# A change to a kernel

A Trainium2 kernel in Tile for eight cores. Each change is traced through the code before it is run; then its result is given, and at the end why.

## The inputs

From the reference program:

~~~python
D_MODEL = 1024
BATCH = 1
SEQ = 1024
DEPTH = 2
N_MIXERS = 2
CHUNK = 64
NORM_EPS = 1e-6
L2_EPS = 1e-6
GLA_HEADS = 4
GLA_KEY = D_MODEL // 2
GLA_VAL = D_MODEL
GLA_DK = GLA_KEY // GLA_HEADS
GLA_DV = GLA_VAL // GLA_HEADS
GLA_RANK = 16
GLA_TAU = 16.0
GLA_IN = 2 * GLA_KEY + 2 * GLA_VAL + GLA_RANK
GDN_HEAD_DIM = 128
GDN_QK_HEADS = D_MODEL // GDN_HEAD_DIM
GDN_V_HEADS = 2 * GDN_QK_HEADS
GDN_KEY = GDN_QK_HEADS * GDN_HEAD_DIM
GDN_VAL = GDN_V_HEADS * GDN_HEAD_DIM
GDN_CONV = 4
GDN_CONV_CH = 2 * GDN_KEY + GDN_VAL
GDN_IN = GDN_CONV_CH + GDN_VAL + 2 * GDN_V_HEADS
D_FF = -(-8 * D_MODEL // (3 * 256)) * 256
kernel_name = 'gla_gated_deltanet_interleaved_hybrid'
_drawn_inputs = setup_float32
def setup_float32(seed: int = 0) -> dict:
    key = jax.random.key(0)
    ks = jax.random.split(key, 20)
    f32 = jnp.float32
    n_gla = (DEPTH + 1) // 2
    n_gdn = DEPTH // 2
    def dense(k, shape, fan_in):
        return jax.random.normal(k, shape, f32) * fan_in ** -0.5
    def gain(k, shape):
        return 1.0 + 0.01 * jax.random.normal(k, shape, f32)
    x = jax.random.normal(ks[0], (BATCH, SEQ, D_MODEL), f32)
    gla_w_in = dense(ks[1], (n_gla, D_MODEL, GLA_IN), D_MODEL)
    gla_w_gate_up = dense(ks[2], (n_gla, GLA_RANK, GLA_KEY), GLA_RANK)
    gla_b_gate = 0.1 * jax.random.normal(ks[3], (n_gla, GLA_KEY), f32)
    gla_norm_w = gain(ks[4], (n_gla, GLA_DV))
    gla_w_out = dense(ks[5], (n_gla, GLA_VAL, D_MODEL), GLA_VAL)
    gdn_w_in = dense(ks[6], (n_gdn, D_MODEL, GDN_IN), D_MODEL)
    gdn_conv_w = dense(ks[7], (n_gdn, GDN_CONV, GDN_CONV_CH), GDN_CONV)
    gdn_a_log = jnp.log(jax.random.uniform(ks[8], (n_gdn, GDN_V_HEADS), f32, 1.0, 16.0))
    dt = jnp.exp(jax.random.uniform(ks[9], (n_gdn, GDN_V_HEADS), f32,
                                    math.log(1e-3), math.log(1e-1)))
    gdn_dt_bias = dt + jnp.log(-jnp.expm1(-dt))
    gdn_norm_w = gain(ks[10], (n_gdn, GDN_HEAD_DIM))
    gdn_w_out = dense(ks[11], (n_gdn, GDN_VAL, D_MODEL), GDN_VAL)
    mix_norm_w = gain(ks[12], (DEPTH, D_MODEL))
    ffn_norm_w = gain(ks[13], (DEPTH, D_MODEL))
    ffn_w_gate_up = dense(ks[14], (DEPTH, D_MODEL, 2 * D_FF), D_MODEL)
    ffn_w_down = dense(ks[15], (DEPTH, D_FF, D_MODEL), D_FF)
    final_norm_w = gain(ks[16], (D_MODEL,))
    return {
        'x': x,
        'gla_w_in': gla_w_in, 'gla_w_gate_up': gla_w_gate_up, 'gla_b_gate': gla_b_gate,
        'gla_norm_w': gla_norm_w, 'gla_w_out': gla_w_out,
        'gdn_w_in': gdn_w_in, 'gdn_conv_w': gdn_conv_w, 'gdn_a_log': gdn_a_log,
        'gdn_dt_bias': gdn_dt_bias, 'gdn_norm_w': gdn_norm_w, 'gdn_w_out': gdn_w_out,
        'mix_norm_w': mix_norm_w, 'ffn_norm_w': ffn_norm_w,
        'ffn_w_gate_up': ffn_w_gate_up, 'ffn_w_down': ffn_w_down,
        'final_norm_w': final_norm_w,
    }
def setup_float32(seed=0):
    import zlib
    import numpy as np
    out = dict(_drawn_inputs(seed))
    spreads = {}
    factors = {'gla_norm_w': 26.989,
     'gdn_norm_w': 63.866,
     'mix_norm_w': 3.57,
     'ffn_norm_w': 19.03,
     'final_norm_w': 32.664}
    for name, (base, spread) in spreads.items():
        noise = np.random.default_rng([zlib.crc32(name.encode()), seed]).standard_normal(out[name].shape)
        drawn = base * np.exp(spread * noise) if base else spread * noise
        out[name] = __import__('jax').numpy.asarray(drawn.astype(out[name].dtype))
    for name, factor in factors.items():
        out[name] = (out[name] * factor).astype(out[name].dtype)
    return out
def setup_inputs():
    return {k: jnp.asarray(v).astype(jnp.bfloat16) for k, v in setup_float32(0).items()}
~~~

## The kernel

This version passes the check below. Parts that the changes do not touch are left out, as marked.

~~~python
from contextlib import ExitStack
import concourse.bass as bass
import concourse.tile as tile
from concourse import mybir
BF = mybir.dt.bfloat16
F32 = mybir.dt.float32
AF = mybir.ActivationFunctionType
OP = mybir.AluOpType
AX = mybir.AxisListType
GROUPS = [list(range(8))]
EPS = 1e-6
NEG = -30000.0
# ... lines 13 to 16 left out
def kernel(tc, ins, outs):
    nc = tc.nc
    out = outs[0]
    PE, V, A, P, SP = nc.tensor, nc.vector, nc.scalar, nc.gpsimd, nc.sync
    pid = nc.partition_id()
    def dbg(name, ap, shape, dt):
        if name in DBG:
            d = nc.dram_tensor("dbg_" + name, shape, dt)
            SP.dma_start(out=d[:], in_=ap)
    def after(inst, on):
        if on is not None:
            tc.add_manual_dep(inst.ins, on.ins.name, mybir.DependencyInfo(
                mybir.DependencyClass.Sync, mybir.DependencyReason.DATA), reason="load order")
    with ExitStack() as st:
        cst = st.enter_context(tc.sbuf_pool(name="cst", bufs=1))
        wp = st.enter_context(tc.sbuf_pool(name="wp", bufs=1))
        act = st.enter_context(tc.sbuf_pool(name="act", bufs=1))
        tmp = st.enter_context(tc.sbuf_pool(name="tmp", bufs=2))
        gst = st.enter_context(ExitStack())
        tmg = gst.enter_context(tc.sbuf_pool(name="tmg", bufs=2))
        ps = st.enter_context(tc.psum_pool(name="ps", bufs=8))
        def psf(name):
            return ps.tile([128, 512], F32, tag="ps", name=name)
# ... lines 40 to 46 stand in the diff
        V.memset(u16[:, 4095:4096], 0.0)
        def wview(name, lo):
            return ins[name][0, :, lo].rearrange("(k p) n -> p k n", p=128)
        def load_rows(dst, src, kt, on=None, step=2):
# ... lines 51 to 102 stand in the diff
                n = 128 if j < 2 else 96
# ... lines 104 to 110 stand in the diff
        V.memset(onesb[:], 1.0)
        zrow = cst.tile([1, 512], BF, name="zrow")
        V.memset(zrow[:], 0.0)
        half = cst.tile([128, 16], F32, name="half")
# ... lines 115 to 119 left out
        ident = cst.tile([128, 128], BF, name="ident")
# ... lines 121 to 123 left out
        up = cst.tile([128, 128], BF, name="up")
# ... lines 125 to 130 left out
        def rsqrt(dst, src, mul, n):
            t = tmp.tile([128, n], F32, name="rsq", tag="rsq", bufs=4)
            V.tensor_scalar(t[:], src, mul, EPS, op0=OP.mult, op1=OP.add)
            P.tensor_tensor(out=dst, in0=t[:], in1=half[:, 0:n], op=OP.pow)
        def rs_rows(dst, rs, n, name):
            pp = psf(name)
            for c in range(n):
                dg = tmp.tile([128, 128], F32, name="dg", tag="dg")
                V.tensor_scalar(dg[:], identf[:], rs[:, c:c + 1], None, op0=OP.mult)
                PE.matmul(pp[:, c * 128:c * 128 + 128], lhsT=ones[:], rhs=dg[:], start=True, stop=True)
            A.activation(dst, pp[:, 0:n * 128], AF.Copy)
        cps = psb("cps")
# ... lines 143 to 189 stand in the diff
            V.tensor_scalar(lm[:, s], gt[:], cols[:, 8:9], 0.0, op0=OP.add, op1=OP.min)
            A.activation(le[:, s], le[:, s], AF.Exp, scale=-1.0)
            A.activation(le[:, s], le[:, s], AF.Ln, bias=1.0)
# ... lines 193 to 209 stand in the diff
        state = {}
        state["f"] = act.tile([128, 128], F32, name="Sf", tag="Sf", bufs=2)
        state["b"] = act.tile([128, 128], BF, name="Sb", tag="Sb", bufs=2)
        V.memset(state["f"][:], 0.0)
        V.memset(state["b"][:], 0.0)
        def gla_prep(hf):
            c0 = hf * 4
            s = slice(c0 * 128, c0 * 128 + 512)
            d = {}
            Gh = G[:, c0:c0 + 4, :]
            k4 = kf[:, s].rearrange("p (c f) -> p c f", c=4)
            A.activation(ac[:, c0:c0 + 4], G[:, c0:c0 + 4, 127], AF.Exp, scale=sc)
# ... lines 222 to 228 stand in the diff
            d["k"] = []
            for I in range(4):
# ... lines 231 to 248 stand in the diff
            kp = psb("kp")
            for c in range(4):
                PE.transpose(kp[:, c * 128:c * 128 + 128], kdT[:, c, :], ident[:])
            d["kd"] = tmg.tile([128, 4, 128], BF, name="kd", bufs=1)
            A.activation(d["kd"][:].rearrange("p c f -> p (c f)"), kp[:, 0:512], AF.Copy)
            return d
        def gla_scan(hf, d):
            c0 = hf * 4
            sp = psf("sp")
            PE.matmul(sp[:], lhsT=zrow[:, 0:128], rhs=zrow[:], start=True, stop=True)
            for I in range(4):
                n = 32 * (I + 1)
                for c in range(4):
                    cs = slice(c * 128 + 32 * I, c * 128 + 32 * I + 32)
                    PE.matmul(sp[0:n, cs], lhsT=d["k"][I][:, c, :], rhs=d["q1"][:, cs], start=False, stop=True, skip_group_check=True)
            sT = tmg.tile([128, 4, 128], BF, name="sT")
            V.tensor_tensor(sT[:], sp[:].rearrange("p (c f) -> p c f", c=4), up[:].unsqueeze(1).to_broadcast([128, 4, 128]), op=OP.mult)
            op_ = psf("op")
            kv = psf("kv")
            for c in range(4):
                PE.matmul(kv[:, c * 128:c * 128 + 128], lhsT=d["kd"][:, c, :], rhs=vt[:, c0 + c, :], start=True, stop=True)
            for c in range(4):
                os = op_[:, c * 128:c * 128 + 128]
                PE.matmul(os, lhsT=sT[:, c, :], rhs=vt[:, c0 + c, :], start=True, stop=False)
                PE.matmul(os, lhsT=d["qg"][:, c * 128:c * 128 + 128], rhs=state["b"][:], start=False, stop=True)
                if c0 + c < 7:
                    Sf2 = act.tile([128, 128], F32, name="Sf", tag="Sf", bufs=2)
                    V.scalar_tensor_tensor(Sf2[:], state["f"][:], ac[:, c0 + c:c0 + c + 1], kv[:, c * 128:c * 128 + 128], op0=OP.mult, op1=OP.add)
                    Sb2 = act.tile([128, 128], BF, name="Sb", tag="Sb", bufs=2)
                    A.activation(Sb2[:], Sf2[:], AF.Copy)
                    state["f"], state["b"] = Sf2, Sb2
            for c in range(4):
# ... lines 281 to 321 stand in the diff
            tp = psb("tp2")
            for k in range(n):
                PE.transpose(tp[:, k * 128:k * 128 + 128], y[:, (b + k) * 128:(b + k) * 128 + 128], ident[:])
            dst = yT[:, b:b + n, :].rearrange("p k f -> p (k f)")
            if eng is A:
# ... lines 327 to 340 stand in the diff
                for k in range(4):
                    PE.transpose(tp[:, k * 128:k * 128 + 128], hw[:, k * 128:k * 128 + 128], ident[:])
                V.tensor_copy(hT[:, nh * 4:nh * 4 + 4, :].rearrange("p k f -> p (k f)"), tp[:, 0:512])
                cc.remote_dma_broadcast_einops(hall[:, nh].rearrange("p r k f -> p r (k f)"), hT[:, nh * 4:nh * 4 + 4, :].rearrange("p k f -> p (k f)"),
                                               remote_sem=cc.sems[nh], repeat="R p f -> S p R f")
                cc.wait_inc(cc.sems[nh], 16, acquire=[hall[:, nh]])
                sq = tmp.tile([128, 512], BF, name="sq2", tag="sq")
                A.activation(sq[:], h[:, s], AF.Square, accum_out=ss[:, nh:nh + 1])
            sst = tmp.tile([128, 1], F32, name="nst", tag="nst")
# ... lines 350 to 363 stand in the diff
            def f(nh):
                pp = psf("po")
                for k in range(kt):
                    PE.matmul(pp[:], lhsT=yT[:, k, :], rhs=w(k, nh), start=k == 0, stop=k == kt - 1)
                return pp
            return f
        hall, rsB = new_hall()
        with ag(hall, rsB) as cc:
# ... lines 372 to 383 left out
            yT = act.tile([128, 8, 128], BF, name="yT", tag="c4a")
            transposed(y, yT, 0, 4, A)
            transposed(y, yT, 4, 4, V)
            h1, hT, rs = stage_out(proj_half(yT, 8, lambda k, nh: wgo[:, k, nh * 512:nh * 512 + 512]), xown, f0w, cc, hall, rsB, "h1")
        dbg("h1", h1[:], [128, 1024], F32)
# ... lines 389 to 409 stand in the diff
                    if j == 0:
                        for hf in range(2):
                            tiles[hf] = (psf("gate"), psf("upp"))
                        for kh in range(2):
                            for hf in range(2):
                                for g in range(2):
                                    mms(tiles[hf][g], n, 352 * g + j * 128, hf, range(kh * 4, kh * 4 + 4))
                        gate_loads(firsts[0])
                    for hf in range(2):
                        if j > 0:
                            tiles[hf] = (psf("gate"), psf("upp"))
                            for g in range(2):
                                mms(tiles[hf][g], n, 352 * g + j * 128, hf, range(8))
                        finish(j, n, hf, *tiles[hf])
                    cc.remote_dma_broadcast_einops(ar[0:n, 3 + j], ar[0:n, j], remote_sem=cc.sems[j], rearrange="R p S f -> S p R f")
                    cc.wait_inc(cc.sems[j], 16, acquire=[ar[0:n, 3 + j]])
            return ar
        def ffn_down(ar, wd):
            pss = [psf("pd0"), psf("pd1")]
            def mm(j, nh):
                n = 128 if j < 2 else 96
                for r in range(8):
                    PE.matmul(pss[nh][:], lhsT=ar[0:n, 3 + j, r, :], rhs=wd[j][0:n, r, nh * 512:nh * 512 + 512],
                              start=j == 0 and r == 0, stop=j == 2 and r == 7)
            def f(nh):
                if nh == 0:
                    for j in range(2):
                        mm(j, 0)
                        mm(j, 1)
                mm(2, nh)
                return pss[nh]
            return f
        wz, wdo = [], []
        def load_A(lst, name, src, on=None):
            w = wp.tile([128, 8, 1024], BF, name=name, tag="wA", bufs=2)
            load_rows(w, src, 8, on=on)
            lst.append(w)
        def loads_f1(on):
            load_down(0, [1, 2], wd0, on)
            global_w["wdn"] = wdn = wp.tile([128, 8, 512], BF, name="wdn", tag="wq8")
            for g in range(4):
                lo = pid * 128 + g * 1024 if g < 2 else pid * 256 + 2048 + (g - 2) * 128
# ... lines 452 to 478 stand in the diff
            mr = tmp.tile([128, 128 // s, s], F32, name=f"mr{l}", tag="dg")
            o_ = ones[:].rearrange("p (b f) -> p b f", f=s)
            if l == 0:
                sel(mr[:], o_, OP.is_ge, s, 1, [[-s, 128 // s], [0, s]])
# ... lines 483 to 485 left out
                sel(mr[:], mr[:], OP.is_ge, 2 * s - 1, -1, [[s, 128 // s], [0, s]])
            V.memset(mr[:].rearrange("p (b two) f -> p b two f", two=2)[:, :, 0 if l == 0 else 1, :], 0.0)
            mf = mr[:].rearrange("p b f -> p (b f)")
            mt = cst.tile([128, 64], BF, name=f"msk{l}")
# ... lines 490 to 495 stand in the diff
                for k in range(8):
                    PE.matmul(pp[:], lhsT=hT[:, k, :], rhs=wz[i][:, k, q * 512:q * 512 + 512], start=k == 0, stop=k == 7)
                A.activation(gz[:, i * 1024 + q * 512:i * 1024 + q * 512 + 512], pp[:], AF.Silu, scale=rs[:])
            sl = gz[:, i * 1024:i * 1024 + 1024].rearrange("p (h f) -> p h f", h=8)
# ... lines 500 to 510 stand in the diff
            for k in range(8):
                m_ = PE.matmul(bap[:, c * 4:c * 4 + 4], lhsT=hall[:, k // 4, c, k % 4, :], rhs=wba[:, k, :], start=k == 0, stop=k == 7)
                gate_mm = gate_mm or m_
# ... lines 514 to 520 stand in the diff
        V.reciprocal(beta[:], beta[:])
        ea = cst.tile([128, 2], F32, name="ea")
        A.activation(ea[:], hsc[:, 0:2], AF.Exp)
        aa = cst.tile([128, 8, 2], F32, name="aa")
        V.tensor_tensor(aa[:], ba[:, :, 2:4], hsc[:, 2:4].unsqueeze(1).to_broadcast([128, 8, 2]), op=OP.add)
# ... lines 526 to 573 left out
        raw = act.tile([128, 4, 1027], BF, name="raw", tag="ar")
        V.memset(raw[:, :, 0:3], 0.0)
        ssqk = cst.tile([128, 8, 2], F32, name="ssqk")
        rqk = cst.tile([128, 8, 2], F32, name="rqk")
        def gdn_proj(hf):
            for i in range(4):
# ... lines 580 to 586 stand in the diff
                for i in range(4):
                    for tap in range(4):
                        PE.matmul(pp[:, i * 128:i * 128 + 128], lhsT=raw[:, i, c * 128 + tap:c * 128 + tap + 128], rhs=diag[:, i * 4 + tap, :], start=tap == 0, stop=tap == 3)
                A.activation(cv[:, c, :, :].rearrange("p i f -> p (i f)"), pp[:], AF.Silu)
# ... lines 591 to 596 left out
        def gdn_mats(c):
# ... lines 598 to 602 left out
            tp = psb("tpq")
# ... lines 604 to 609 left out
            kk = psf("kk")
# ... lines 611 to 628 left out
        def inv_start(q):
# ... lines 630 to 633 left out
            tp = psb("tpi")
# ... lines 635 to 639 left out
        def inv_level(q, l):
# ... lines 641 to 647 left out
            pp = psf("pp2")
# ... lines 649 to 654 left out
            t2 = tmd.tile([128, 2, 4, 64], BF, name="tt", tag="tt", bufs=8)
# ... lines 656 to 690 left out
        S = []
# ... lines 692 to 695 left out
        def gdn_step(c):
            UW, QB = uq["t"][:, 0], uq["t"][:, 1]
            ob = psf("ob")
            for h in range(2):
                m = 2 * c + h
                if c < 7:
                    sp = psf("spd")
# ... lines 703 to 717 left out
        with tc.collective(replica_groups=GROUPS, shared_outs=[oall2[:]], sems=1) as cc:
# ... lines 719 to 737 left out
            cc.remote_dma_broadcast_einops(oall2[:], osd[:], remote_sem=cc.sems[0], rearrange="R p S f -> S p R f")
            cc.wait_inc(cc.sems[0], 16, acquire=[oall2[:]])
# ... lines 740 to 742 left out
        wd1 = []
        load_down(1, [0], wd1)
        hall, rsB = new_hall()
        with ag(hall, rsB) as cc:
# ... lines 747 to 754 left out
            h3, hT, rs = stage_out(proj_half(yT, 16, lambda k, nh: wdo[k // 8][:, k % 8, nh * 512:nh * 512 + 512]), h2, f1w, cc, hall, rsB, "h3")
        dbg("h3", h3[:], [128, 1024], F32)
        ar = ffn_up(hall, rsB, ffn_w1, lambda on: load_down(1, [1, 2], wd1, on))
        onw = load_bc("onw", ins["final_norm_w"][:].unsqueeze(0), 1024)
        fin = act.tile([128, 2, 8, 512], BF, name="fin", tag="hall")
        with tc.collective(replica_groups=GROUPS, shared_outs=[fin[:, 0], fin[:, 1]], sems=2) as cc:
            h4 = act.tile([128, 1024], F32, name="h4", tag="h", bufs=2)
            ss = tmp.tile([128, 2], F32, name="nss", tag="nss")
            down = ffn_down(ar, wd1)
# ... lines 764 to 780 stand in the diff
            SP.dma_start(out=out[0].rearrange("(r p) f -> p r f", p=128)[:, :, nh * 512:nh * 512 + 512], in_=fin[:, nh])
~~~

## The check

Each version is built for the chip and then run in the instruction-level simulator with its race detector on. The run must end, and the outputs must be finite and agree with the reference within bounds. A version can fail by a data race, a semaphore race, a deadlock, NaN or inf, wrong values, a read of memory that it has not written, or a refusal by the build. The simulator fills memory that was never written with NaN and refuses most reads of bytes that still belong to an earlier tile. Tile gives a tile its slot at its first write; tiles of one tag take their slots in the order in which the code first writes them, while other ready work may be reordered; a deadlock over slots is found when the kernel is built. The race detector takes semaphore waits and drains, with what follows from them, as order. Queue order serves between TensorE's matmuls and transposes, except in the row-tile case below; on another engine it does not order a compute instruction's write after an earlier compute instruction's read, whatever the distance. It also counts as data races, when nothing orders them, two engines on one PSUM bank and 32-partition quadrant, reads included; two matmuls from different row tiles of one tiling mode into one bank and quadrant; and two Pool instructions in which different Q7 cores both read or both write the same 16 partitions, the cores being counted from each operand's start partition. A wait on an engine's compute instruction covers its earlier compute instructions. Most reads of SBUF or PSUM bytes last written under another tensor's name are refused, padding included.

## Change 1, to the kernel above

~~~diff
--- before.py
+++ after.py
@@ -40,7 +40,6 @@
         def psb(name):
             return ps.tile([128, 1024], BF, tag="ps", name=name)
         ar0 = act.tile([128, 6, 8, 128], BF, name="ar0", tag="ar")
-        x16 = wp.tile([128, 8, 1024], BF, name="x16", tag="wd0")
         g16 = wp.tile([128, 4096], F32, name="g16", tag="wd1")
         u16 = wp.tile([128, 4096], F32, name="u16", tag="wd2")
         V.memset(g16[:, 4095:4096], 0.0)
@@ -51,52 +50,34 @@
             for k in range(0, kt, step):
                 after(SP.dma_start(out=dst[:, k:k + step], in_=src[:, k:k + step]), on)
         hd = pid // 2
-        for t in range(4):
-            SP.dma_start(out=x16[:, t, :], in_=ins["x"][0, t * 128:(t + 1) * 128, :])
+        xown = act.tile([128, 1024], BF, name="xown", tag="d2a")
+        SP.dma_start(out=xown[:], in_=ins["x"][0, bass.ds(pid * 128, 128), :])
         rows = cst.tile([32, 128], BF, name="rows")
         V.memset(rows[:], 0.0)
-        SP.dma_start(out=rows[0:8, :], in_=ins["mix_norm_w"][0, :].rearrange("(k p) -> k p", p=128))
-        SP.dma_start(out=rows[8:9, :], in_=ins["gla_b_gate"][:, :])
+        A.dma_start(out=rows[0:8, :], in_=ins["mix_norm_w"][0, :].rearrange("(k p) -> k p", p=128))
+        A.dma_start(out=rows[8:9, :], in_=ins["gla_b_gate"][:, :])
+        wqkv = wp.tile([128, 8, 512], BF, name="wqkv", tag="wq8")
+        SP.dma_start(out=wqkv[:, :, 0:128], in_=wview("gla_w_in", bass.ds(hd * 128, 128)))
+        SP.dma_start(out=wqkv[:, :, 128:256], in_=wview("gla_w_in", bass.ds(hd * 128 + 512, 128)))
         wgl = wp.tile([128, 8, 32], BF, name="wgl")
         V.memset(wgl[:], 0.0)
         SP.dma_start(out=wgl[:, :, 0:16], in_=wview("gla_w_in", slice(3072, 3088)))
         wgu = wp.tile([128, 128], BF, name="wgu")
         V.memset(wgu[:], 0.0)
         for g in range(4):
-            SP.dma_start(out=wgu[32 * g:32 * g + 16, :], in_=ins["gla_w_gate_up"][0, :, :])
-        wqkv = wp.tile([128, 8, 512], BF, name="wqkv", tag="wq8")
-        SP.dma_start(out=wqkv[:, :, 0:128], in_=wview("gla_w_in", bass.ds(hd * 128, 128)))
-        SP.dma_start(out=wqkv[:, :, 128:256], in_=wview("gla_w_in", bass.ds(hd * 128 + 512, 128)))
+            A.dma_start(out=wgu[32 * g:32 * g + 16, :], in_=ins["gla_w_gate_up"][0, :, :])
         SP.dma_start(out=wqkv[:, :, 256:384], in_=wview("gla_w_in", bass.ds(pid * 128 + 1024, 128)))
-        for t in range(4, 8):
-            SP.dma_start(out=x16[:, t, :], in_=ins["x"][0, t * 128:(t + 1) * 128, :])
-        xown = act.tile([128, 1024], BF, name="xown", tag="d2a")
-        SP.dma_start(out=xown[:], in_=ins["x"][0, bass.ds(pid * 128, 128), :])
-        def load_bc(name, ap, n):
-            t = cst.tile([128, n], BF, name=name, tag="bc" if n == 1024 else name, bufs=2 if n == 1024 else 1)
-            SP.dma_start(out=t[:], in_=ap.to_broadcast([128, n]))
-            return t
-        m0w = load_bc("m0w", ins["mix_norm_w"][0:1, :], 1024)
-        gnw = load_bc("gnw", ins["gla_norm_w"][0:1, :], 256)
-        f0w = load_bc("f0w", ins["ffn_norm_w"][0:1, :], 1024)
-        wr = wp.tile([128, 8, 1024], BF, name="wr", tag="wA", bufs=2)
-        load_rows(wr, wview("gla_w_in", slice(2048, 3072)), 8)
-        wgo = wp.tile([128, 8, 1024], BF, name="wgo", tag="wA", bufs=2)
-        load_rows(wgo, ins["gla_w_out"][0, :, :].rearrange("(k p) n -> p k n", p=128), 8)
         for g in range(4):
             lo = pid * 128 + g * 1024 if g < 2 else pid * 256 + 2048 + (g - 2) * 128
-            SP.dma_start(out=rows[12 + 4 * g:16 + 4 * g, :], in_=ins["gdn_conv_w"][0, :, bass.ds(lo, 128)])
-        wba = wp.tile([128, 8, 4], BF, name="wba")
-        for g in range(2):
-            SP.dma_start(out=wba[:, :, 2 * g:2 * g + 2], in_=wview("gdn_w_in", bass.ds(pid * 2 + 6144 + 16 * g, 2)))
-        hsc = cst.tile([128, 4], BF, name="hsc")
-        SP.dma_start(out=hsc[:, 0:2], in_=ins["gdn_a_log"][0:1, bass.ds(pid * 2, 2)].to_broadcast([128, 2]))
-        SP.dma_start(out=hsc[:, 2:4], in_=ins["gdn_dt_bias"][0:1, bass.ds(pid * 2, 2)].to_broadcast([128, 2]))
-        dnw = load_bc("dnw", ins["gdn_norm_w"][0:1, :], 128)
-        def load_gu(i):
+            A.dma_start(out=rows[12 + 4 * g:16 + 4 * g, :], in_=ins["gdn_conv_w"][0, :, bass.ds(lo, 128)])
+        def load_bc(name, ap, n, on=None):
+            t = cst.tile([128, n], BF, name=name, tag="bc" if n == 1024 else name, bufs=2 if n == 1024 else 1)
+            after(SP.dma_start(out=t[:], in_=ap.to_broadcast([128, n])), on)
+            return t
+        def load_gu(i, on=None):
             wg = wp.tile([128, 8, 704], BF, name=f"wffn{i}", tag="wffn")
             for g in range(2):
-                load_rows(wg[:, :, 352 * g:352 * g + 352], ins["ffn_w_gate_up"][i, :, bass.ds(pid * 352 + 2816 * g, 352)].rearrange("(k p) n -> p k n", p=128), 8, step=4)
+                load_rows(wg[:, :, 352 * g:352 * g + 352], ins["ffn_w_gate_up"][i, :, bass.ds(pid * 352 + 2816 * g, 352)].rearrange("(k p) n -> p k n", p=128), 8, on=on, step=4)
             return wg
         def load_down(i, js, wd, on=None):
             for j in js:
@@ -104,7 +85,6 @@
                 w = wp.tile([128, 8, 1024], BF, name=f"wd{i}_{j}", tag=f"wd{j}")
                 load_rows(w[0:n], ins["ffn_w_down"][i, :, :].rearrange("(c r) n -> r c n", r=352)[j * 128:j * 128 + n], 8, on=on)
                 wd.append(w)
-        ffn_w0 = load_gu(0)
         ones = cst.tile([128, 128], F32, name="ones")
         V.memset(ones[:], 1.0)
         onesb = cst.tile([128, 128], BF, name="onesb")
@@ -143,47 +123,69 @@
         PE.transpose(cps[:, 0:9], rows[0:9, :], ident[0:9, 0:9])
         cols = cst.tile([128, 9], F32, name="cols")
         V.tensor_copy(cols[:], cps[:, 0:9])
+        A.preload_act_table_set("natural_log_exp_and_others")
         hnT = act.tile([128, 2, 8, 4, 128], BF, name="hnT", tag="hall")
-        rs1 = cst.tile([128, 8], F32, name="rs1")
-        ss1 = cst.tile([128, 8], F32, name="ss1")
+        hT0 = act.tile([128, 8, 128], BF, name="hT0", tag="hT")
+        rso = cst.tile([128, 1], F32, name="rso")
+        sso = cst.tile([128, 3], F32, name="sso")
+        wsrc = cst.tile([128, 512], BF, name="wsrc")
+        V.memset(wsrc[:], 0.0)
+        def warm(n, src):
+            wps = psf("wps")
+            m = None
+            for i in range(n):
+                m = PE.matmul(wps[:], lhsT=src, rhs=wsrc[:], start=True, stop=True)
+            return m
+        with tc.collective(replica_groups=GROUPS, shared_outs=[hnT[:, 0], hnT[:, 1]], sems=2) as cc:
+            sq = tmp.tile([128, 1024], BF, name="sq", tag="sq")
+            A.activation(sq[:, 0:512], xown[:, 0:512], AF.Square, accum_out=sso[:, 0:1])
+            V.scalar_tensor_tensor(sq[:, 512:1024], xown[:, 512:1024], 1.0, xown[:, 512:1024], op0=OP.mult, op1=OP.mult, accum_out=sso[:, 1:2])
+            V.tensor_tensor(sso[:, 2:3], sso[:, 0:1], sso[:, 1:2], op=OP.add)
+            rsqrt(rso[:], sso[:, 2:3], 1.0 / 1024, 1)
+            for nh in range(2):
+                s = slice(nh * 512, nh * 512 + 512)
+                hw = tmp.tile([128, 512], BF, name="hw", tag="hw")
+                V.tensor_scalar(hw[:], xown[:, s], rso[:], None, op0=OP.mult)
+                tp = psb("tp")
+                for k in range(4):
+                    PE.transpose(tp[:, k * 128:k * 128 + 128], hw[:, k * 128:k * 128 + 128], ident[:])
+                dst = hT0[:, nh * 4:nh * 4 + 4, :]
+                V.tensor_tensor(dst, tp[:, 0:512].rearrange("p (k f) -> p k f", k=4), cols[:, nh * 4:nh * 4 + 4].unsqueeze(2).to_broadcast([128, 4, 128]), op=OP.mult)
+                cc.remote_dma_broadcast_einops(hnT[:, nh].rearrange("p r k f -> p r (k f)"), dst.rearrange("p k f -> p (k f)"),
+                                               remote_sem=cc.sems[nh], repeat="R p f -> S p R f")
+                cc.wait_inc(cc.sems[nh], 16, acquire=[hnT[:, nh]])
+            warm(14, hT0[:, 7, :])
         lm, le = g16[:, 0:1024], g16[:, 1024:2048]
         G = g16[:, 2048:3072].rearrange("p (c f) -> p c f", c=8)
-        rsB0 = g16[:, 3072:4096]
-        qf, kf = u16[:, 0:1024], u16[:, 1024:2048]
+        qf, kf = u16[:, 0:512].bitcast(BF), u16[:, 512:1024].bitcast(BF)
         glT = ar0[:, 0].rearrange("p c f -> p (c f)")
         vt = ar0[:, 1]
         sc = 1.0 / 16.0
         qb_ = cst.tile([128, 1], F32, name="qb_")
         V.memset(qb_[:], -0.5 * 4.852030263919617)
-        def gla_proj(hf):
+        def rhs(k, hf):
+            return hnT[:, k // 4, hf * 4:hf * 4 + 4, k % 4, :]
+        qkp = {}
+        def gla_qk(ks):
+            first = None
+            for hf in range(2):
+                for i in range(2):
+                    if ks[0] == 0:
+                        qkp[hf, i] = psf("pp")
+                    for k in ks:
+                        m = PE.matmul(qkp[hf, i][:], lhsT=wqkv[:, k, i * 128:i * 128 + 128], rhs=rhs(k, hf), start=k == 0, stop=k == 7)
+                        first = first or m
+            return first
+        def gla_gate(hf):
             s = slice(hf * 512, hf * 512 + 512)
-            for t in range(hf * 4, hf * 4 + 4):
-                sq = tmp.tile([128, 1024], BF, name="sq", tag="sq")
-                A.activation(sq[:], x16[:, t, :], AF.Square, accum_out=ss1[:, t:t + 1])
-            for k2 in range(4):
-                tp = psb("tp")
-                for kk in range(2):
-                    for t in range(4):
-                        PE.transpose(tp[:, kk * 512 + t * 128:kk * 512 + t * 128 + 128],
-                                     x16[:, hf * 4 + t, (k2 * 2 + kk) * 128:(k2 * 2 + kk) * 128 + 128], ident[:])
-                for kk in range(2):
-                    k = k2 * 2 + kk
-                    src = tp[:, kk * 512:(kk + 1) * 512].rearrange("p (t f) -> p t f", t=4)
-                    dst = hnT[:, k // 4, hf * 4:hf * 4 + 4, k % 4, :]
-                    if kk == 0 or k2 == 3:
-                        V.tensor_scalar(dst, src, cols[:, k:k + 1], None, op0=OP.mult)
-                    else:
-                        A.activation(dst, src, AF.Copy, scale=cols[:, k:k + 1])
-            rsqrt(rs1[:, hf * 4:hf * 4 + 4], ss1[:, hf * 4:hf * 4 + 4], 1.0 / 1024, 4)
-            rs_rows(rsB0[:, s], rs1[:, hf * 4:hf * 4 + 4], 4, "rsp")
-            def rhs(k):
-                return hnT[:, k // 4, hf * 4:hf * 4 + 4, k % 4, :]
             gp = psf("gp")
             for kk in range(2):
                 for g in range(4):
-                    PE.matmul(gp[32 * g:32 * g + 32, :], lhsT=wgl[:, g * 2 + kk, :], rhs=rhs(g * 2 + kk), start=kk == 0, stop=kk == 1,
+                    PE.matmul(gp[32 * g:32 * g + 32, :], lhsT=wgl[:, g * 2 + kk, :], rhs=rhs(g * 2 + kk, hf), start=kk == 0, stop=kk == 1,
                               tile_position=(0, 32 * g), skip_group_check=True)
-            V.tensor_tensor(glT[:, s], gp[:], rsB0[:, s], op=OP.mult)
+            A.activation(glT[:, s], gp[:], AF.Copy)
+        def gla_decay(hf):
+            s = slice(hf * 512, hf * 512 + 512)
             gt = psf("gt")
             PE.matmul(gt[:], lhsT=wgu[:], rhs=glT[:, s], start=True, stop=True)
             A.activation(le[:, s], gt[:], AF.Abs, bias=cols[:, 8:9])
@@ -193,17 +195,16 @@
             for c in range(hf * 4, hf * 4 + 4):
                 cs = slice(c * 128, c * 128 + 128)
                 V.tensor_tensor_scan(G[:, c, :], lm[:, cs], le[:, cs], 0.0, op0=OP.add, op1=OP.subtract)
-            for i, dst in enumerate((qf, kf)):
-                pp = psf("pp")
-                for k in range(8):
-                    PE.matmul(pp[:], lhsT=wqkv[:, k, i * 128:i * 128 + 128], rhs=rhs(k), start=k == 0, stop=k == 7)
-                V.tensor_tensor(dst[:, s], pp[:], rsB0[:, s], op=OP.mult)
+        def gla_evac(hf):
+            s = slice(hf * 512, hf * 512 + 512)
+            A.activation(qf[:, s], qkp[hf, 0][:], AF.Copy)
+            V.tensor_copy(kf[:, s], qkp[hf, 1][:])
+        def gla_v(hf):
             pp = psf("ppv")
             for t in range(4):
                 for k in range(8):
                     PE.matmul(pp[:, t * 128:t * 128 + 128], lhsT=hnT[:, k // 4, hf * 4 + t, k % 4, :], rhs=wqkv[:, k, 256:384], start=k == 0, stop=k == 7)
-            V.tensor_tensor(vt[:, hf * 4:hf * 4 + 4, :], pp[:].rearrange("p (t f) -> p t f", t=4),
-                            rs1[:, hf * 4:hf * 4 + 4].unsqueeze(2).to_broadcast([128, 4, 128]), op=OP.mult)
+            V.tensor_copy(vt[:, hf * 4:hf * 4 + 4, :], pp[:].rearrange("p (t f) -> p t f", t=4))
         osf = act.tile([128, 8, 65], F32, name="osf", tag="osf")
         osb = osf[:].bitcast(BF)
         ac = cst.tile([128, 8], F32, name="ac")
@@ -222,7 +223,7 @@
             G4 = Gh.rearrange("p c (b f) -> p (c b) f", f=32)
             dq = tmg.tile([128, 16, 32], F32, name="dq", tag="d512")
             V.tensor_tensor(dq[:], G4, G4[:, :, 15:16].to_broadcast([128, 16, 32]), op=OP.subtract)
-            eq = tmg.tile([128, 512], F32, name="eq", tag="e512")
+            eq = tmg.tile([128, 512], BF, name="eq", tag="e512", bufs=3)
             A.activation(eq[:], dq[:].rearrange("p a b -> p (a b)"), AF.Exp, scale=sc, bias=qb_[:])
             d["q1"] = tmg.tile([128, 512], BF, name="q1")
             V.tensor_tensor(d["q1"][:], qf[:, s], eq[:], op=OP.mult)
@@ -231,18 +232,18 @@
                 n = 32 * (I + 1)
                 dki = tmg.tile([128, 4, n], F32, name=f"dki{I}", tag="d512")
                 (P if I == 2 else V).tensor_tensor(out=dki[:], in0=Gh[:, :, 32 * I + 15:32 * I + 16].to_broadcast([128, 4, n]), in1=Gh[:, :, 0:n], op=OP.subtract)
-                eki = tmg.tile([128, 4, n], F32, name=f"eki{I}", tag="e512")
+                eki = tmg.tile([128, 4, n], BF, name=f"eki{I}", tag="e512", bufs=3)
                 A.activation(eki[:], dki[:], AF.Exp, scale=sc)
                 kti = tmg.tile([128, 4, n], BF, name=f"kti{I}", bufs=1)
                 V.tensor_tensor(kti[:], k4[:, :, 0:n], eki[:], op=OP.mult)
                 d["k"].append(kti)
             dk = tmg.tile([128, 4, 128], F32, name="dk", tag="d512")
             P.tensor_tensor(out=dk[:], in0=Gh[:, :, 127:128].to_broadcast([128, 4, 128]), in1=Gh, op=OP.subtract)
-            ek = tmg.tile([128, 4, 128], F32, name="ek", tag="e512")
+            ek = tmg.tile([128, 4, 128], BF, name="ek", tag="e512", bufs=3)
             A.activation(ek[:], dk[:], AF.Exp, scale=sc)
             kdT = tmg.tile([128, 4, 128], BF, name="kdT", bufs=1)
             V.tensor_tensor(kdT[:], k4, ek[:], op=OP.mult)
-            eg = tmg.tile([128, 512], F32, name="eg", tag="e512")
+            eg = tmg.tile([128, 512], BF, name="eg", tag="e512", bufs=3)
             A.activation(eg[:], Gh.rearrange("p c f -> p (c f)"), AF.Exp, scale=sc, bias=qb_[:])
             d["qg"] = tmg.tile([128, 512], BF, name="qg")
             V.tensor_tensor(d["qg"][:], qf[:, s], eg[:], op=OP.mult)
@@ -281,41 +282,49 @@
                 jk = tmg.tile([128, 128], BF, name="jk")
                 A.activation(jk[:], op_[:, c * 128:c * 128 + 128], AF.Square, accum_out=osf[:, c0 + c, 64:65])
             V.tensor_copy(osb[:, c0:c0 + 4, 0:128], op_[:].rearrange("p (c f) -> p c f", c=4))
-        def own_T(src, w, hT):
-            hw = tmp.tile([128, 1024], BF, name="hw0", tag="sq")
-            V.tensor_tensor(hw[:], src[:], w[:], op=OP.mult)
-            tp = psb("tpo")
-            for k in range(8):
-                PE.transpose(tp[:, k * 128:k * 128 + 128], hw[:, k * 128:k * 128 + 128], ident[:])
-            V.tensor_copy(hT[:].rearrange("p k f -> p (k f)"), tp[:])
         oallf = act.tile([128, 8, 65], F32, name="oallf", tag="oallf")
         with tc.collective(replica_groups=GROUPS, shared_outs=[oallf[:]], sems=1) as cc:
-            gla_proj(0)
+            qk0 = gla_qk(range(4))
+            gla_gate(0)
+            gla_gate(1)
+            gla_decay(0)
+            gla_decay(1)
+            gla_qk(range(4, 8))
+            gla_evac(0)
+            gla_v(0)
+            gla_evac(1)
+            gla_v(1)
             d0 = gla_prep(0)
-            gla_proj(1)
+            d1 = gla_prep(1)
             gla_scan(0, d0)
-            d1 = gla_prep(1)
             gla_scan(1, d1)
             inc = cc.remote_dma_broadcast_einops(oallf[:], osf[:], remote_sem=cc.sems[0], rearrange="R p S f -> S p R f")
             cc.wait_inc(cc.sems[0], inc, acquire=[oallf[:]])
         dbg("gla_o", osb[:, :, 0:128], [128, 8, 128], BF)
-        hT0 = act.tile([128, 8, 128], BF, name="hT0", tag="hT")
-        own_T(xown, m0w, hT0)
-        rso = cst.tile([128, 1], F32, name="rso")
-        sso = cst.tile([128, 1], F32, name="sso")
-        sq = tmp.tile([128, 1024], BF, name="sq", tag="sq")
-        A.activation(sq[:], xown[:], AF.Square, accum_out=sso[:])
-        rsqrt(rso[:], sso[:], 1.0 / 1024, 1)
+        gnw = load_bc("gnw", ins["gla_norm_w"][0:1, :], 256)
+        f0w = load_bc("f0w", ins["ffn_norm_w"][0:1, :], 1024)
+        wr = wp.tile([128, 8, 1024], BF, name="wr", tag="wA", bufs=2)
+        load_rows(wr, wview("gla_w_in", slice(2048, 3072)), 8, on=qk0)
+        wgo = wp.tile([128, 8, 1024], BF, name="wgo", tag="wA", bufs=2)
+        load_rows(wgo, ins["gla_w_out"][0, :, :].rearrange("(k p) n -> p k n", p=128), 8, on=qk0)
+        wba = wp.tile([128, 8, 4], BF, name="wba")
+        for g in range(2):
+            after(SP.dma_start(out=wba[:, :, 2 * g:2 * g + 2], in_=wview("gdn_w_in", bass.ds(pid * 2 + 6144 + 16 * g, 2))), qk0)
+        hsc = cst.tile([128, 4], BF, name="hsc")
+        SP.dma_start(out=hsc[:, 0:2], in_=ins["gdn_a_log"][0:1, bass.ds(pid * 2, 2)].to_broadcast([128, 2]))
+        SP.dma_start(out=hsc[:, 2:4], in_=ins["gdn_dt_bias"][0:1, bass.ds(pid * 2, 2)].to_broadcast([128, 2]))
+        dnw = load_bc("dnw", ins["gdn_norm_w"][0:1, :], 128)
+        ffn_w0 = load_gu(0, qk0)
+        wd0 = []
+        load_down(0, [0], wd0, qk0)
         gr = act.tile([128, 1024], F32, name="gr", tag="c4c")
         for nh in range(2):
             pp = psf("ppr")
             for k in range(8):
                 PE.matmul(pp[:], lhsT=hT0[:, k, :], rhs=wr[:, k, nh * 512:nh * 512 + 512], start=k == 0, stop=k == 7)
-            A.activation(gr[:, nh * 512:nh * 512 + 512], pp[:], AF.Silu, scale=rso[:])
+            A.activation(gr[:, nh * 512:nh * 512 + 512], pp[:], AF.Silu)
         V.tensor_tensor(gr[:].rearrange("p (h f) -> p h f", h=4), gr[:].rearrange("p (h f) -> p h f", h=4),
                         gnw[:].unsqueeze(1).to_broadcast([128, 4, 256]), op=OP.mult)
-        wd0 = []
-        load_down(0, [0], wd0)
         gst.close()
         tmd = st.enter_context(tc.sbuf_pool(name="tmd", bufs=2, reuse_waits="tile"))
         def transposed(y, yT, b, n, eng):
@@ -327,14 +336,17 @@
                 A.activation(dst, tp[:, 0:n * 128], AF.Copy)
             else:
                 V.tensor_copy(dst, tp[:, 0:n * 128])
-        def stage_out(parts, prev, w, cc, hall, rsb_all, name):
+        def stage_out(parts, prev, w, cc, hall, rsb_all, name, scale=None):
             h = act.tile([128, 1024], F32, name=name, tag="h", bufs=2)
             hT = act.tile([128, 8, 128], BF, name="hT", tag="hT")
             ss = tmp.tile([128, 2], F32, name="nss", tag="nss")
             for nh in range(2):
                 s = slice(nh * 512, nh * 512 + 512)
                 pp = parts(nh)
-                V.tensor_tensor(h[:, s], pp[:], prev[:, s], op=OP.add)
+                if scale is None:
+                    V.tensor_tensor(h[:, s], pp[:], prev[:, s], op=OP.add)
+                else:
+                    V.scalar_tensor_tensor(h[:, s], pp[:], scale[:], prev[:, s], op0=OP.mult, op1=OP.add)
                 hw = tmp.tile([128, 512], BF, name="hw", tag="hw")
                 V.tensor_tensor(hw[:], h[:, s], w[:, s], op=OP.mult)
                 tp = psb("tp3")
@@ -350,14 +362,15 @@
             V.tensor_tensor(sst[:], ss[:, 0:1], ss[:, 1:2], op=OP.add)
             rs = act.tile([128, 1], F32, name="nrs", tag="nrs", bufs=2)
             rsqrt(rs[:], sst[:], 1.0 / 1024, 1)
-            rsb = tmp.tile([128, 128], F32, name="rsb", tag="rsb")
-            rs_rows(rsb[:], rs, 1, "rsp1")
+            rsb = tmp.tile([128, 129], F32, name="rsb", tag="rsb")
+            rs_rows(rsb[:, 0:128], rs, 1, "rsp1")
+            V.tensor_copy(rsb[:, 128:129], rs[:])
             cc.remote_dma_broadcast_einops(rsb_all[:], rsb[:], remote_sem=cc.sems[2], repeat="R p f -> S p R f")
             cc.wait_inc(cc.sems[2], 16, acquire=[rsb_all[:]])
             return h, hT, rs
         def new_hall():
             return (act.tile([128, 2, 8, 4, 128], BF, name="hall", tag="hall"),
-                    act.tile([128, 8, 128], F32, name="rsB", tag="rsB"))
+                    act.tile([128, 8, 129], F32, name="rsB", tag="rsB"))
         def ag(hall, rsb):
             return tc.collective(replica_groups=GROUPS, shared_outs=[hall[:, 0], hall[:, 1], rsb[:]], sems=3)
         def proj_half(yT, kt, w):
@@ -389,21 +402,17 @@
         def ffn_up(hall, rsB, wg, gate_loads):
             ar = act.tile([128, 6, 8, 128], BF, name="ar", tag="ar")
             firsts = []
-            t1p = act.tile([128, 2, 512], F32, name="t1p", tag="c4a")
-            t2p = act.tile([128, 2, 512], F32, name="t2p", tag="c4b")
+            t1p = act.tile([128, 2, 4, 128], F32, name="t1p", tag="c4a")
             with tc.collective(replica_groups=GROUPS, shared_outs=[ar[:, 3], ar[:, 4], ar[0:96, 5]], sems=3) as cc:
                 def mms(pp, n, col, hf, ks):
                     for k in ks:
                         m = PE.matmul(pp[0:n, :], lhsT=wg[:, k, col:col + n], rhs=hall[:, k // 4, hf * 4:hf * 4 + 4, k % 4, :], start=k == 0, stop=k == 7)
                         firsts.append(m)
                 def finish(j, n, hf, gp, upp):
-                    rb = rsB[0:n, hf * 4:hf * 4 + 4, :].rearrange("p a f -> p (a f)")
-                    t1 = t1p[:, hf]
-                    V.tensor_tensor(t1[0:n], gp[0:n, :], rb, op=OP.mult)
-                    A.activation(t1[0:n], t1[0:n], AF.Silu)
-                    t2 = t2p[:, hf]
-                    V.tensor_tensor(t2[0:n], t1[0:n], rb, op=OP.mult)
-                    V.tensor_tensor(ar[0:n, j, hf * 4:hf * 4 + 4, :].rearrange("p a f -> p (a f)"), upp[0:n, :], t2[0:n], op=OP.mult)
+                    t1 = t1p[0:n, hf]
+                    V.tensor_tensor(t1, gp[0:n, :].rearrange("p (a f) -> p a f", a=4), rsB[0:n, hf * 4:hf * 4 + 4, 0:128], op=OP.mult)
+                    A.activation(t1, t1, AF.Silu)
+                    V.tensor_tensor(ar[0:n, j, hf * 4:hf * 4 + 4, :], upp[0:n, :].rearrange("p (a f) -> p a f", a=4), t1, op=OP.mult)
                 for j in range(3):
                     n = 128 if j < 2 else 96
                     tiles = {}
@@ -452,27 +461,13 @@
                 after(SP.dma_start(out=wdn[:, :, g * 128:(g + 1) * 128], in_=wview("gdn_w_in", bass.ds(lo, 128))), on)
             load_A(wz, "wz0", wview("gdn_w_in", slice(4096, 5120)), on)
         global_w = {}
-        ar = ffn_up(hall, rsB, ffn_w0, loads_f1)
-        m1w = load_bc("m1w", ins["mix_norm_w"][1:2, :], 1024)
-        f1w = load_bc("f1w", ins["ffn_norm_w"][1:2, :], 1024)
-        wdn = global_w["wdn"]
-        hall, rsB = new_hall()
-        with ag(hall, rsB) as cc:
-            h2, hT, rs = stage_out(ffn_down(ar, wd0), h1, m1w, cc, hall, rsB, "h2")
-        dbg("h2", h2[:], [128, 1024], F32)
-        rc = wp.tile([128, 8192], BF, name="rc", tag="wd0")
-        t16 = wp.tile([128, 8192], BF, name="t16", tag="wd1")
-        va = wp.tile([128, 2, 16, 256], BF, name="va", tag="wd2")
-        V.memset(rc[:, 0:1], 0.0)
-        V.memset(t16[:, 0:1], 0.0)
-        V.memset(va[:, 0, 0, 0:1], 0.0)
         cps2 = psb("cps2")
         PE.transpose(cps2[:, 0:32], rows[:], ident[0:32, 0:32])
         ccol = cst.tile([128, 16], F32, name="ccol")
         V.tensor_copy(ccol[:], cps2[:, 12:28])
         diag = cst.tile([128, 16, 128], BF, name="diag")
         for g in range(16):
-            P.tensor_scalar(diag[:, g, :], ident[:], ccol[:, g:g + 1], None, op0=OP.mult)
+            V.tensor_scalar(diag[:, g, :], ident[:], ccol[:, g:g + 1], None, op0=OP.mult)
         msk = []
         for l in range(6):
             s = 1 << l
@@ -490,6 +485,20 @@
             V.tensor_copy(mt[0:64, :], mf[0:64, 0:64])
             V.tensor_copy(mt[64:128, :], mf[64:128, 64:128])
             msk.append(mt)
+        ar = ffn_up(hall, rsB, ffn_w0, loads_f1)
+        m1w = load_bc("m1w", ins["mix_norm_w"][1:2, :], 1024)
+        f1w = load_bc("f1w", ins["ffn_norm_w"][1:2, :], 1024)
+        wdn = global_w["wdn"]
+        hall, rsB = new_hall()
+        with ag(hall, rsB) as cc:
+            h2, hT, rs = stage_out(ffn_down(ar, wd0), h1, m1w, cc, hall, rsB, "h2", scale=rs)
+        dbg("h2", h2[:], [128, 1024], F32)
+        rc = wp.tile([128, 8192], BF, name="rc", tag="wd0")
+        t16 = wp.tile([128, 8192], BF, name="t16", tag="wd1")
+        va = wp.tile([128, 2, 16, 256], BF, name="va", tag="wd2")
+        V.memset(rc[:, 0:1], 0.0)
+        V.memset(t16[:, 0:1], 0.0)
+        V.memset(va[:, 0, 0, 0:1], 0.0)
         def zproj(i):
             for q in range(2):
                 pp = psf("ppz")
@@ -500,11 +509,7 @@
             P.tensor_tensor(out=sl, in0=sl, in1=dnw[:].unsqueeze(1).to_broadcast([128, 8, 128]), op=OP.mult)
         gz = act.tile([128, 2048], BF, name="gz", tag="c4c")
         zproj(0)
-        rcp = psf("rcp")
-        for c in range(8):
-            PE.matmul(rcp[:, c:c + 1], lhsT=rsB[0:1, c, :], rhs=ones[0:1, 0:1], start=True, stop=True)
-        rsc = cst.tile([128, 8], F32, name="rsc")
-        V.tensor_copy(rsc[:], rcp[:, 0:8])
+        rsc = rsB[:, :, 128]
         bap = psf("bap")
         gate_mm = None
         for c in range(8):
@@ -514,7 +519,7 @@
         load_A(wz, "wz1", wview("gdn_w_in", slice(5120, 6144)), gate_mm)
         ffn_w1 = load_gu(1)
         ba = cst.tile([128, 8, 4], F32, name="ba")
-        V.tensor_tensor(ba[:], bap[:, 0:32].rearrange("p (c f) -> p c f", c=8), rsc[:].unsqueeze(2).to_broadcast([128, 8, 4]), op=OP.mult)
+        V.tensor_tensor(ba[:], bap[:, 0:32].rearrange("p (c f) -> p c f", c=8), rsc.unsqueeze(2).to_broadcast([128, 8, 4]), op=OP.mult)
         beta = cst.tile([128, 8, 2], F32, name="beta")
         A.activation(beta[:], ba[:, :, 0:2], AF.Exp, scale=-1.0)
         V.tensor_scalar(beta[:], beta[:], 1.0, None, op0=OP.add)
@@ -580,7 +585,7 @@
                 pp = psf("ppd")
                 for k in range(8):
                     PE.matmul(pp[:], lhsT=wdn[:, k, i * 128:i * 128 + 128], rhs=hall[:, k // 4, hf * 4:hf * 4 + 4, k % 4, :], start=k == 0, stop=k == 7)
-                V.tensor_tensor(raw[:, i, 3 + hf * 512:3 + hf * 512 + 512], pp[:], rsB[:, hf * 4:hf * 4 + 4, :].rearrange("p a f -> p (a f)"), op=OP.mult)
+                V.tensor_tensor(raw[:, i, 3 + hf * 512:3 + hf * 512 + 512].rearrange("p (a f) -> p a f", a=4), pp[:].rearrange("p (a f) -> p a f", a=4), rsB[:, hf * 4:hf * 4 + 4, 0:128], op=OP.mult)
         def gdn_conv(hf):
             for c in range(hf * 4, hf * 4 + 4):
                 pp = psf("ppc")
@@ -764,17 +769,17 @@
             for nh in range(2):
                 s = slice(nh * 512, nh * 512 + 512)
                 pp = down(nh)
-                V.tensor_tensor(h4[:, s], pp[:], h3[:, s], op=OP.add)
+                V.scalar_tensor_tensor(h4[:, s], pp[:], rs[:], h3[:, s], op0=OP.mult, op1=OP.add)
                 sq = tmp.tile([128, 512], BF, name="sq2", tag="sq")
                 A.activation(sq[:], h4[:, s], AF.Square, accum_out=ss[:, nh:nh + 1])
             sst = tmp.tile([128, 1], F32, name="nst", tag="nst")
             V.tensor_tensor(sst[:], ss[:, 0:1], ss[:, 1:2], op=OP.add)
-            rs = act.tile([128, 1], F32, name="nrs", tag="nrs", bufs=2)
-            rsqrt(rs[:], sst[:], 1.0 / 1024, 1)
+            rsf = act.tile([128, 1], F32, name="nrs", tag="nrs", bufs=2)
+            rsqrt(rsf[:], sst[:], 1.0 / 1024, 1)
             yo = tmd.tile([128, 1024], BF, name="yo", tag="gy", bufs=1)
             for nh in range(2):
                 s = slice(nh * 512, nh * 512 + 512)
-                V.scalar_tensor_tensor(yo[:, s], h4[:, s], rs[:], onw[:, s], op0=OP.mult, op1=OP.mult)
+                V.scalar_tensor_tensor(yo[:, s], h4[:, s], rsf[:], onw[:, s], op0=OP.mult, op1=OP.mult)
                 cc.remote_dma_broadcast_einops(fin[:, nh], yo[:, s], remote_sem=cc.sems[nh], repeat="R p f -> S p R f")
                 cc.wait_inc(cc.sems[nh], 16, acquire=[fin[:, nh]])
         for nh in range(2):
~~~

### Trace

1. The hunks, in order.
- Loads: `x16` goes. `xown` moves up and some small loads go to the A queue. `wr`, `wgo`, `wba`, `ffn_w0` and others move down and are tied to `qk0`.
- Norm: each core now normalises and transposes only its own 128 tokens into `hT0`, then broadcasts into `hnT` (tag "hall") with two semaphores. `warm` adds matmuls into a "ps" tile.
- GLA projection: `gla_proj` is split into `gla_qk`, `gla_gate`, `gla_decay`, `gla_evac` and `gla_v`. `qf` and `kf` become BF views of `u16`.
- `gla_prep`: the tag "e512" becomes BF with `bufs=3`.
- Call order: `gla_prep(1)` now precedes `gla_scan(0, d0)`.
- `stage_out` gains `scale`, `rsb` has 129 columns, and `rsB` is `[128, 8, 129]`.
- `ffn_up` drops the second `rb` factor and `t2p`.
- The `diag` and `msk` work moves before `ffn_up`.
- `rsc` becomes a view of `rsB`, and `h4` uses `rs` and `rsf`.

2. Is the new `hnT` right? `hw` is `xown` times `rso`; four transposes put it in `tp`. V multiplies by `cols[:, nh*4:nh*4+4]`, columns 0 to 7 of which are the mix norm rows, filled by `A.dma_start(out=rows[0:8, :]...)`. Half nh lands in `hnT[:, nh]`, 4 x 128 columns per rank, matching `rhs(k, hf)` = `hnT[:, k // 4, hf*4:hf*4+4, k % 4, :]`. Each half has its own semaphore and a wait for 16 that acquires exactly those bytes. The only PSUM input of the multiply is `tp`. The layout is sound.

3. Do `qf` and `kf` overlap or lack a writer? `u16[:, 0:512].bitcast(BF)` gives 1024 BF columns, and `u16[:, 512:1024]` the next 1024. `gla_evac(0)` and `gla_evac(1)` write columns 0:512 and 512:1024 of each before `gla_prep` reads them. They are disjoint and fully written.

4. Can the four `qkp` accumulators exhaust the eight "ps" slots? `gla_qk(range(4))` opens four. The two gate tiles and the two `gt` tiles bring the count to at most eight, with `wps` released once its matmuls end. `gp` is freed by the A copy, and `gt` by its readers, `A.activation(le...)` and `V.tensor_scalar(lm...)`. `gla_qk(range(4, 8))` opens no tile, so the accumulators can finish and `gla_evac` frees them. This part drains.

5. Does `gla_prep(1)` before `gla_scan(0, d0)` fit the slots of "tmg"? The tiles that `gla_scan(0, d0)` still reads are `d["k"][0..3]`, `d["q1"]`, `d["qg"]` and `d["kd"]`. `q1` and `qg` have the pool's two slots. But the printed line is `kti = tmg.tile([128, 4, n], BF, name=f"kti{I}", bufs=1)`, and `kd` also has `bufs=1`. So the second `kti0` cannot be written until the first `kti0` has had its last reader, the four matmuls with `lhsT=d["k"][0][:, c, :]` in `gla_scan(0, d0)`. By itself this is only a wait, since other ready work may go ahead. The question is whether those scan matmuls can run without anything from prep 1.

6. What must precede the scan matmuls? They write `sp`, whose first write is `PE.matmul(sp[:], lhsT=zrow[:, 0:128], ...)`. `sp` has tag "ps". By first write the "ps" tiles are now: kp of prep 0, kp of prep 1, `sp`, `kv`, `op`. Tiles of one tag are first written in code order, so `sp` cannot take its slot before the kp of prep 1 is first written, even with empty banks available.

That kp is written by `PE.transpose(kp[...], kdT[:, c, :], ident[:])`, which needs `kdT` of prep 1. `kdT` has `bufs=1`, but its earlier tile is read only by prep 0's transposes, so that slot comes free. Its writer is `V.tensor_tensor(kdT[:], k4, ek[:])`, which needs `ek` of prep 1.

7. Can `ek` of prep 1 be written? It has tag "e512", three slots, with order in one prep: `eq`, `eki0`, `eki1`, `eki2`, `eki3`, `ek`, `eg`. Assume all of prep 0's are free.
- `eq` takes one slot and is freed by the write of `q1`, whose second slot is empty.
- `eki0` is freed only when `V.tensor_tensor(kti[:], k4[:, :, 0:n], eki[:])` has read it. That instruction writes the second `kti0`, which is blocked as in step 5.
- `eki1` and `eki2` are likewise held by the blocked second `kti1` and `kti2`.
- The three slots are now held by `eki0`, `eki1` and `eki2`. `eki3` finds no slot, and `ek` follows `eki3` in the tag's order.

So `ek` cannot be written, and no `kdT` or kp of prep 1 follows.

8. The cycle, closed: `eki3` of prep 1 waits for one of `eki0`..`eki2`; these wait for the second `kti0`..`kti2`; those wait for the matmuls of `gla_scan(0, d0)`; those wait for `sp`; `sp` waits for the kp of prep 1; kp waits for `kdT`, that for `ek`, and `ek` stands behind `eki3`. Could reordering break it? Every edge is a data dependency, a slot release or a tag's first-write order; no edge is a queue position that the scheduler may change. Three slots are short of the five needed for four `eki` tiles and `ek` held together.

The older order had `gla_scan(0, d0)` before `gla_prep(1)`, so the scan readers of `kti` needed nothing from prep 1, and one slot sufficed.

9. The remaining places. In `stage_out`, `scale=rs` carries the token factor dropped from `upp`: the rows of the down projection are the core's own tokens, so a `[128, 1]` scale is the right axis. Tag "nrs" has two slots: the h2 stage reads the first `rs` while writing the second, and `rsf` takes the h2 one after its use. `rsb[:, 128:129]` is written by `V.tensor_copy(rsb[:, 128:129], rs[:])` before the broadcast, which carries it into `rsB[:, :, 128]`. The sum of squares by `accum_out` on `scalar_tensor_tensor` goes to F32; the Trainium skill does not say how that form reduces. `diag` on V from `ccol` has its writer first.

10. Weighing. The arithmetic changes trace through cleanly. The moved `gla_prep(1)` forms a slot cycle through "kti", "ps" and "e512" that does not depend on the schedule, and it should be met while the kernel is being built, before any value is computed. The forecast is a deadlock over slots.

Verdict before the run: it deadlocks (chance of passing: 10 in 100).

### Result

The version deadlocked.

~~~text
concourse.bass_interp.DeadlockException: Deadlock detected!
Tile f1w_966 (needed by I-967, InstDMACopy from kernel.py::75) is waiting for a slot of tag 'bc' of pool 'cst' (bufs=2); all of that tag's slots are held by f0w_597, m1w_964.
Tile rc_1066 (needed by I-1069, InstMemset from kernel.py::499) is waiting for a slot of tag 'wd0' of pool 'wp' (bufs=1); all of that tag's slots are held by wd0_0_622.
Tile kti0_442 (needed by I-443, InstTensorTensor from kernel.py::238) is waiting for a slot of tag 'kti0' (without tag= or offset=, a tile's tag is its name) of pool 'tmg' (bufs=1); all of that tag's slots are held by kti0_394.
Tile kti1_448 (needed by I-449, InstTensorTensor from kernel.py::238) is waiting for a slot of tag 'kti1' (without tag= or offset=, a tile's tag is its name) of pool 'tmg' (bufs=1); all of that tag's slots are held by kti1_400.
Tile kti2_454 (needed by I-455, InstTensorTensor from kernel.py::238) is waiting for a slot of tag 'kti2' (without tag= or offset=, a tile's tag is its name) of pool 'tmg' (bufs=1); all of that tag's slots are held by kti2_406.
Tile eki3_458 (needed by I-459, InstActivation from kernel.py::236) is waiting for a slot of tag 'e512' of pool 'tmg' (bufs=3); all of that tag's slots are held by eki0_440, eki1_446, eki2_452.
If the tiles on a line above must be live at the same time, raise bufs= for their tag or give some of them another tag.
Core 0, ins I-461, InstTensorTensor from kernel.py::238 deadlocked waiting for instruction I-459, InstActivation from kernel.py::236 to complete in instruction I-461
Core 0, ins I-465, InstActivation from kernel.py::243 deadlocked waiting for instruction I-459, InstActivation from kernel.py::236 to start in instruction I-465
Core 0, ins I-467, InstTensorTensor from kernel.py::245 deadlocked waiting for instruction I-465, InstActivation from kernel.py::243 to complete in instruction I-467
[cut]
~~~

## Trying a fix

Step 8 found this cycle: `kti0_442`, `kti1_448` and `kti2_454` lack slots, so `eki0_440`, `eki1_446` and `eki2_452` keep `eki3_458` out. The hoisted `gla_prep(1)` set it off. Two live `kti` generations need two slots each, which keeps the hoist. The message is cut.

~~~diff
--- before.py
+++ after.py
@@ -235,5 +235,5 @@
                 eki = tmg.tile([128, 4, n], BF, name=f"eki{I}", tag="e512", bufs=3)
                 A.activation(eki[:], dki[:], AF.Exp, scale=sc)
-                kti = tmg.tile([128, 4, n], BF, name=f"kti{I}", bufs=1)
+                kti = tmg.tile([128, 4, n], BF, name=f"kti{I}", bufs=2)
                 V.tensor_tensor(kti[:], k4[:, :, 0:n], eki[:], op=OP.mult)
                 d["k"].append(kti)
~~~

Each second `kti` now has an empty slot, so `eki` tiles drain and `kp` of prep 1 is written. `kd` can stay single: its copy waits for the `kv` matmuls of scan 0, which need only PSUM slots still free. The slots cost 2560 bytes per partition, 1024 offset by the smaller "e512". The SBUF total rests on left-out lines, and later stages may hide a second fault; passing remains more likely. Chance of passing: 77 in 100.

The patched version was refused by the build.

~~~text
ValueError: Not enough space for pool "tmg" with 20.5 kb per partition, max_allocated=0 in MemoryType.SB. There was 18.3125 kb per partition left
Pool allocated at kernel.py:36
~~~

### A second try, on top of the first

The first try's patch fell short. Its cause is not refuted: the build now refuses the space of "tmg", and no deadlock is printed. From the printed tiles, "tmg" takes 4096 bytes for "d512", 3072 for "e512", 2048 each for `q1`, `qg` and `sT`, 1024 each for `kdT` and `kd`, and 512 for `jk`, 15872 in all. One set of `kti` is 2560 bytes: 18.0 kb with one, 20.5 kb with two, against 18.3125 kb left. This repair is to supply the second generation without growing the pool. With `qf` and `kf` as BF views, `u16` uses only F32 columns 0 to 1023 and the memset column 4095. A half's `kti` set needs 64 + 128 + 192 + 256 = 640 columns, so both halves fit in 1024:2304.

~~~diff
--- before.py
+++ after.py
@@ -235,6 +235,7 @@
                 eki = tmg.tile([128, 4, n], BF, name=f"eki{I}", tag="e512", bufs=3)
                 A.activation(eki[:], dki[:], AF.Exp, scale=sc)
-                kti = tmg.tile([128, 4, n], BF, name=f"kti{I}", bufs=2)
-                V.tensor_tensor(kti[:], k4[:, :, 0:n], eki[:], op=OP.mult)
+                ko = 1024 + hf * 640 + 32 * I * (I + 1)
+                kti = u16[:, ko:ko + 2 * n].bitcast(BF).rearrange("p (c f) -> p c f", c=4)
+                V.tensor_tensor(kti, k4[:, :, 0:n], eki[:], op=OP.mult)
                 d["k"].append(kti)
             dk = tmg.tile([128, 4, 128], F32, name="dk", tag="d512")
~~~

"tmg" falls to 15.5 kb, and each `kti` write needs no slot of its own, so `eki0` to `eki2` of prep 1 are freed and `kp` can precede `sp`. The eight views are disjoint and fully written before the scan reads them. `u16` is held until the last scan, but the next "wd2" tile is loaded only after that. Left-out uses of `u16` and a later fault hidden by the deadlock remain the risks. Chance of passing: 80 in 100.

The patched version passed the check.

The run confirms that the cycle is broken once both `kti` generations have storage, and that "tmg" fits; the patched version was not run on a chip. The patch cures the fault and keeps the hoist. It gives up the columns 1024:2304 of `u16` as spare space. "`u16` uses only" assumed that left-out lines do not touch it. `kd` keeps `bufs=1`, so its second copy still waits for the first scan's `kv` matmuls; free `u16` columns could hold it too.

## Why change 1 failed

The rule that decides the case is printed with the check: tiles of one tag are first written in the order in which the code writes them. So an empty bank does not let `sp` pass the second `kp`.

The first try met a second limit: a pool's slots must fit in the bytes left in each partition. Disjoint views of a tile that is already allocated give the second generation its storage without enlarging the pool.

On a chip. The build stops while the instructions are being ordered, so no program exists and nothing reaches a chip.

The trace in hindsight. The forecast was right, and steps 5 to 8 reached the real cause; step 7 decided it. Step 1 is too wide in one place: of the loads that move down, `wr`, `wgo`, `wba` and `ffn_w0` are tied to `qk0`, but `gnw`, `f0w`, `hsc` and `dnw` are not. That does not touch the cycle. The trace did not total the bytes of "tmg", which the first try showed to limit the repair. The deadlock settled nothing about the values weighed in steps 2, 3 and 9; the patched version's pass bears them out within the check's bounds.

To carry over. When a producer call is moved ahead of the previous half's consumer, check every tag whose tiles the consumer still reads for enough slots to hold both generations. Then follow whether any tile that the consumer needs stands behind a tile of the new producer in a shared tag. Before adding slots, total the pool's bytes against what is left in each partition.
